# A change to a kernel

A Trainium2 kernel in Tile for eight cores. Each change is traced through the code before it is run; then its result is given, and at the end why.

## The inputs

From the reference program:

~~~python
D_MODEL = 1024
BATCH = 1
SEQ = 256
DEPTH = 1
LRU_HEADS = 8
LRU_WIDTH = D_MODEL // 2
LRU_HEAD_DIM = LRU_WIDTH // LRU_HEADS
LRU_CONV = 4
LRU_C = 8.0
ATTN_HEADS = 8
ATTN_WIDTH = D_MODEL // 2
HEAD_DIM = ATTN_WIDTH // ATTN_HEADS
MIX_WIDTH = LRU_WIDTH + ATTN_WIDTH
IN_WIDTH = 2 * LRU_WIDTH + 3 * ATTN_WIDTH
MOBA_BLOCK = 256
MOBA_TOPK = 3
Q_CHUNK = 32
D_FF = 2816
FFN_CONV = 3
EPS = 1e-6
kernel_name = 'hybrid_rglru_moba_convffn'
_drawn_inputs = setup_float32
def setup_float32(seed: int = 0) -> dict:
    key = jax.random.key(0)
    ks = jax.random.split(key, 24)
    f32 = jnp.float32
    def nrm(k, shape, scale):
        return jax.random.normal(k, shape, f32) * scale
    def gain(k, n):
        return 1.0 + 0.05 * jax.random.normal(k, (DEPTH, n), f32)
    u = jax.random.uniform(ks[11], (DEPTH, LRU_WIDTH), f32, 0.9, 0.999)
    a_base = u ** (1.0 / LRU_C)
    return {
        'x': nrm(ks[0], (BATCH, SEQ, D_MODEL), 1.0),
        'mix_norm_g': gain(ks[1], D_MODEL),
        'w_in': nrm(ks[2], (DEPTH, D_MODEL, IN_WIDTH), D_MODEL ** -0.5),
        'lru_conv_w': nrm(ks[3], (DEPTH, LRU_CONV, LRU_WIDTH), LRU_CONV ** -0.5),
        'lru_conv_b': nrm(ks[4], (DEPTH, LRU_WIDTH), 0.02),
        'lru_w_a': nrm(ks[5], (DEPTH, LRU_HEADS, LRU_HEAD_DIM, LRU_HEAD_DIM), LRU_HEAD_DIM ** -0.5),
        'lru_b_a': nrm(ks[6], (DEPTH, LRU_WIDTH), 0.02),
        'lru_w_i': nrm(ks[7], (DEPTH, LRU_HEADS, LRU_HEAD_DIM, LRU_HEAD_DIM), LRU_HEAD_DIM ** -0.5),
        'lru_b_i': nrm(ks[8], (DEPTH, LRU_WIDTH), 0.02),
        'lru_lambda': jnp.log(a_base) - jnp.log1p(-a_base),
        'q_norm_g': gain(ks[9], HEAD_DIM),
        'k_norm_g': gain(ks[10], HEAD_DIM),
        'lru_out_g': gain(ks[12], LRU_WIDTH),
        'attn_out_g': gain(ks[13], ATTN_WIDTH),
        'w_out': nrm(ks[14], (DEPTH, MIX_WIDTH, D_MODEL), MIX_WIDTH ** -0.5),
        'ffn_norm_g': gain(ks[15], D_MODEL),
        'w_up': nrm(ks[16], (DEPTH, D_MODEL, 2 * D_FF), D_MODEL ** -0.5),
        'ffn_conv_w': nrm(ks[17], (DEPTH, FFN_CONV, 2 * D_FF), FFN_CONV ** -0.5),
        'ffn_conv_b': nrm(ks[18], (DEPTH, 2 * D_FF), 0.02),
        'w_down': nrm(ks[19], (DEPTH, D_FF, D_MODEL), D_FF ** -0.5),
    }
def setup_float32(seed=0):
    import zlib
    import numpy as np
    out = dict(_drawn_inputs(seed))
    spreads = {}
    factors = {'lru_b_a': 21.553, 'lru_b_i': 8.0, 'ffn_conv_b': 4.836}
    for name, (base, spread) in spreads.items():
        noise = np.random.default_rng([zlib.crc32(name.encode()), seed]).standard_normal(out[name].shape)
        drawn = base * np.exp(spread * noise) if base else spread * noise
        out[name] = jnp.asarray(drawn.astype(out[name].dtype))
    for name, factor in factors.items():
        out[name] = (out[name] * factor).astype(out[name].dtype)
    return out
def setup_inputs():
    return {k: jnp.asarray(v).astype(jnp.bfloat16) for k, v in setup_float32(0).items()}
~~~

## The kernel

This version passes the check below. Lines that stand in the diff are not repeated here, as marked.

~~~python
import numpy as np
import ml_dtypes
import concourse.bass as bass
from concourse import mybir
BF = mybir.dt.bfloat16
F32 = mybir.dt.float32
ACT = mybir.ActivationFunctionType
ALU = mybir.AluOpType
AX = mybir.AxisListType
ET = mybir.EngineType
ALL = ("core_a", "core_b", "hbm")
# ... lines 12 to 18 stand in the diff
        "w_down": (None, ALL, None),
        "lru_conv_w": (None, None, ALL),
        "lru_conv_b": (None, ALL),
        "lru_w_a": (None, ALL, None, None),
        "lru_b_a": (None, ALL),
# ... lines 24 to 29 stand in the diff
        bufs = {}
        for name, shape in (("evy", [128, 8, 256]), ("evs", [128, 8, 4]), ("evx", [128, 8, 256]), ("evq", [128, 8, 2]),
                            ("evd", [128, 2, 8, 128]), ("evf", [128, 2, 8, 128])):
            bufs[name] = sb.tile(shape, BF, name=name)
        with tc.collective(replica_groups=[list(range(8))], shared_outs=[b[:] for b in bufs.values()], sems=6) as cc:
            with tc.manual_schedule(engines=MANUAL):
                body(tc, ins, outs, sb, ps, cc, **bufs)
def body(tc, ins, outs, sb, ps, cc, evy, evs, evx, evq, evd, evf):
    nc = tc.nc
    V, S, P, G = nc.vector, nc.scalar, nc.tensor, nc.gpsimd
    bf16 = ml_dtypes.bfloat16
    def T(name, shape, dt=BF):
        return sb.tile(shape, dt, name=name)
    def PS(name, bank, dt=F32):
# ... lines 44 to 56 stand in the diff
    def wload(c, g0, g1):
        for g in range(g0, g1):
            nc.sync.dma_start(out=w[:, :, c + (g - g0) * 64:c + (g - g0 + 1) * 64], in_=wsrc[:, :, g, bass.ds(pid * 64, 64)])
    wload(0, 0, 1)
# ... lines 61 to 154 stand in the diff
    ss = T("ss", [128, 2], F32)
    ms = T("ms", [128, 2], F32)
    rs = T("rs", [128, 2], F32)
# ... lines 158 to 171 stand in the diff
        S.activation(junk[:], x_sb[:, t, :], ACT.Square, accum_out=ss[:, t:t + 1])
# ... lines 173 to 211 stand in the diff
            for hh in range(2):
# ... lines 213 to 231 stand in the diff
    psQ = PS("psQ", 5)
    P.matmul(psQ[:, 0:256], onesb[:, 0:128], dge[:], start=True, stop=False)
    P.matmul(psQ[:, 0:256], bones[:], sq[:], start=False, stop=True)
# ... lines 235 to 352 stand in the diff
    S.activation(r4[:], r4[:], ACT.Exp, scale=-0.5)
    x2 = T("x2", [128, 2, 128], F32)
    xt = T("xt", [128, 256])
    sx = T("sx", [128, 2], F32)
    sxb = T("sxb", [128, 2])
    psPs = [PS(f"psP{t}", 6 + t) for t in range(2)]
    for t in range(2):
        for r in range(8):
            P.matmul(psPs[t][:, 0:256], evy[:, r, t * 128:(t + 1) * 128], wo2[:, r, :], start=(r == 0), stop=(r == 7))
    for t in range(2):
        V.scalar_tensor_tensor(x2[:, t, :], psPs[t][:, 0:128], r4[:, t:t + 1], xo[:, t, :], op0=ALU.mult, op1=ALU.add)
        V.scalar_tensor_tensor(x2[:, t, :], psPs[t][:, 128:256], r4[:, 2 + t:3 + t], x2[:, t, :], op0=ALU.mult, op1=ALU.add)
# ... lines 365 to 393 stand in the diff
    def up(i, bank):
        b, hh = i % 3, i // 3
        n = FB[b]
        psU = PS(f"psU{i}", bank)
        for k in range(8):
            P.matmul(psU[0:n, 0:256], wu[:, k, hh * 352 + b * 128:hh * 352 + b * 128 + n], evx[:, k, :], start=(k == 0), stop=(k == 7))
        return psU
    def evac(i, psU):
        n = FB[i % 3]
        V.tensor_tensor(out=upb[0:n, i, 2:258], in0=psU[0:n, 0:256], in1=rb[0:n, :], op=ALU.mult)
    def conv(i, bank):
        n = FB[i % 3]
        pc = PS(f"psc{i}", bank)
        for j in range(3):
            P.matmul(pc[0:n, 0:256], dfw[0:n, i, j, 0:n], upb[0:n, i, j:j + 256], start=(j == 0), stop=(j == 2))
        return pc
    def glu(b, pg_, pv_):
        n = FB[b]
        S.activation(ga[0:n, b, :], pg_[0:n, 0:256], ACT.Gelu_apprx_tanh, bias=fpf[0:n, b, 6:7])
        V.scalar_tensor_tensor(act[0:n, b, :], pv_[0:n, 0:256], fpf[0:n, b, 7:8], ga[0:n, b, :], op0=ALU.add, op1=ALU.mult)
    def down(b):
        n = FB[b]
        for t in range(2):
            for c in range(2):
                if b == 0:
                    psD[t, c] = PS(f"psD{t}{c}", 4 + t * 2 + c)
# ... lines 420 to 426 stand in the diff
    evac(3, u3)
    u1 = up(1, 2)
    evac(1, u1)
    u4 = up(4, 3)
    evac(4, u4)
    c0 = conv(0, 0)
    c3 = conv(3, 1)
    glu(0, c0, c3)
    u2 = up(2, 2)
    evac(2, u2)
    u5 = up(5, 3)
    evac(5, u5)
    c1 = conv(1, 0)
    c4 = conv(4, 1)
    glu(1, c1, c4)
    down(0)
    c2 = conv(2, 2)
    c5 = conv(5, 3)
    glu(2, c2, c5)
    down(1)
    down(2)
    dsend = T("dsend", [128, 2, 8, 128])
    fsend = T("fsend", [128, 2, 128])
    rsem, gsem = (s3, s4), (s5, s6)
    for t in range(2):
        V.tensor_copy(out=dsend[:, t, 0:4, :], in_=psD[t, 0][:].rearrange("p (s c) -> p s c", s=4))
        S.copy(dsend[:, t, 4:8, :], psD[t, 1][:].rearrange("p (s c) -> p s c", s=4))
        cc.remote_dma_broadcast_einops(evd[:, t], dsend[:, t], remote_sem=rsem[t], rearrange="R p S f -> S p R f")
    warm(6, 2)
    for t in range(2):
        cc.wait_inc(rsem[t], 16, acquire=[evd[:, t]])
        psF = PS(f"psF{t}", t)
        for r in range(8):
            P.matmul(psF[:, 0:128], identb[:], evd[:, t, r, :], start=(r == 0), stop=(r == 7))
        V.tensor_tensor(out=fsend[:, t, :], in0=psF[:, 0:128], in1=x2[:, t, :], op=ALU.add)
        cc.remote_dma_broadcast_einops(evf[:, t], fsend[:, t, :], remote_sem=gsem[t], repeat="R p f -> S p R f")
    od = outs[0][0].rearrange("(t p) c -> p t c", p=128)
    for t in range(2):
        cc.wait_inc(gsem[t], 16, acquire=[evf[:, t]])
        eng = nc.sync if t == 0 else nc.scalar
        eng.dma_start(out=od[:, t], in_=evf[:, t].rearrange("p r c -> p (r c)"))
~~~

## The check

Each version is built for the chip and then run in the instruction-level simulator with its race detector on. The run must end, and the outputs must be finite and agree with the reference within bounds. A version can fail by a data race, a semaphore race, a deadlock, NaN or inf, wrong values, a read of memory that it has not written, or a refusal by the build. The simulator fills memory that was never written with NaN and refuses most reads of bytes that still belong to an earlier tile. Tile gives a tile its slot at its first write; tiles of one tag take their slots in the order in which the code first writes them, while other ready work may be reordered; a deadlock over slots is found when the kernel is built.

## Change 1, to the kernel above

~~~diff
--- before.py
+++ after.py
@@ -12,7 +12,7 @@
 EPS = 1e-6
 FB = (128, 128, 96)
 C0 = 0.7978845608028654
-MANUAL = {ET.PE}
+MANUAL = {ET.PE, ET.DVE, ET.Activation, ET.Pool, ET.SP}
 def input_shard_spec():
     return {
         "w_out": (None, None, ALL),
@@ -24,6 +24,9 @@
         "lru_w_i": (None, ALL, None, None),
         "lru_b_i": (None, ALL),
         "lru_lambda": (None, ALL),
+        "lru_out_g": (None, ALL),
+        "attn_out_g": (None, ALL),
+        "ffn_norm_g": (None, ALL),
     }
 def kernel(tc, ins, outs):
     with tc.sbuf_pool(name="sb", bufs=1) as sb, tc.psum_pool(name="ps", bufs=1) as ps:
@@ -44,13 +47,30 @@
         return ps.tile([128, 512] if dt == F32 else [128, 1024], dt, name=name, tag=f"bank{bank}")
     slopes = 2.0 ** -(np.arange(8) + 1.0)
     alibi_d = nc.inline_tensor((slopes[:, None] * np.arange(256)[None, :]).astype(np.float32).astype(bf16), name="c_alibi")
+    pra = T("pra", [16, 128])
+    prb = T("prb", [16, 128])
     pg = T("pg", [8, 128])
-    nc.sync.dma_start(out=pg[:], in_=ins["mix_norm_g"][0].rearrange("(k p) -> k p", p=128))
+    wbd = T("wbd", [128, 2, 128])
+    V.memset(pra[:], 0.0)
+    V.memset(wbd[:], 0.0)
+    V.memset(prb[:], 0.0)
+    onesb = T("onesb", [128, 512])
+    V.memset(onesb[:, 0:128], 1.0)
+    identb = T("identb", [128, 128])
+    G.affine_select(out=identb[:], in_=onesb[:, 0:128], compare_op=ALU.is_equal, fill=0.0, base=0, pattern=[[-1, 128]], channel_multiplier=1)
+    def row2(eng, dst, name):
+        eng.dma_start(out=dst.rearrange("r (h c) -> r h c", h=2), in_=ins[name][0:1, :].unsqueeze(1).broadcast_to([1, 2, 64]))
+    S.dma_start(out=pra[0:4, :].rearrange("r (h c) -> r h c", h=2), in_=ins["lru_conv_w"][0].unsqueeze(1).broadcast_to([4, 2, 64]))
+    S.dma_start(out=pg[:], in_=ins["mix_norm_g"][0].rearrange("(k p) -> k p", p=128))
+    S.dma_start(out=pra[8:9, 0:64], in_=ins["q_norm_g"][0:1, :])
+    S.dma_start(out=pra[8:9, 64:128], in_=ins["k_norm_g"][0:1, :])
+    row2(S, pra[5:6, :], "lru_b_i")
+    row2(S, pra[6:7, :], "lru_b_a")
+    S.preload_act_table_set("natural_log_exp_and_others")
     x_sb = T("x_sb", [128, 2, 1024])
     xr_ = ins["x"][0].rearrange("(t p) d -> p t d", p=128)
-    S.dma_start(out=x_sb[:, 0, :], in_=xr_[:, 0, :])
-    S.dma_start(out=x_sb[:, 1, :], in_=xr_[:, 1, :])
-    S.preload_act_table_set("natural_log_exp_and_others")
+    nc.sync.dma_start(out=x_sb[:, 0, :], in_=xr_[:, 0, :])
+    nc.sync.dma_start(out=x_sb[:, 1, :], in_=xr_[:, 1, :])
     pid = nc.sync.partition_id()
     w = T("w", [128, 8, 320])
     wsrc = ins["w_in"][0].rearrange("(k p) (g c) -> p k g c", p=128, g=5)
@@ -61,94 +81,73 @@
     wload(64, 2, 4)
     wload(192, 1, 2)
     wload(256, 4, 5)
-    onesb = T("onesb", [128, 512])
-    V.memset(onesb[:], 1.0)
-    identb = T("identb", [128, 128])
-    G.affine_select(out=identb[:], in_=onesb[:, 0:128], compare_op=ALU.is_equal, fill=0.0, base=0, pattern=[[-1, 128]], channel_multiplier=1)
-    pr = T("pr", [16, 128])
-    V.memset(pr[:], 0.0)
-    wbd = T("wbd", [128, 2, 128])
-    V.memset(wbd[:], 0.0)
+    wo2 = T("wo2", [128, 8, 256])
+    wosrc = ins["w_out"][0].rearrange("(h r p) c -> h p r c", h=2, p=64)
+    xo = T("xo", [128, 2, 128])
+    wu = T("wu", [128, 8, 704])
+    wusrc = ins["w_up"][0].rearrange("(k p) (h c) -> p k h c", p=128, h=2)
+    wd = T("wd", [128, 3, 1024])
+    nc.sync.dma_start(out=wo2[0:64, :, 0:128], in_=wosrc[0])
+    nc.sync.dma_start(out=wo2[64:128, :, 128:256], in_=wosrc[1])
+    nc.sync.dma_start(out=xo[:], in_=xr_[:, :, bass.ds(pid * 128, 128)])
+    nc.sync.dma_start(out=wu[:, :, 0:352], in_=wusrc[:, :, 0, bass.ds(pid * 352, 352)])
+    nc.sync.dma_start(out=wu[:, :, 352:704], in_=wusrc[:, :, 1, bass.ds(pid * 352, 352)])
+    for hh in range(2):
+        c = slice(hh * 64, hh * 64 + 64)
+        G.dma_start(out=wbd[c, 1, c], in_=ins["lru_w_a"][0, 0])
+        G.dma_start(out=wbd[c, 0, c], in_=ins["lru_w_i"][0, 0])
+    row2(G, pra[4:5, :], "lru_conv_b")
+    row2(G, prb[0:1, :], "lru_lambda")
+    pidg = G.partition_id()
     qT = T("qT", [128, 256])
     kT = T("kT", [128, 256])
+    V.memset(kT[64:128, :], 0.0)
     V.memset(qT[64:128, :], 0.0)
-    V.memset(qT[64:65, :], 1.0)
-    V.memset(kT[64:128, :], 0.0)
-    for hh in range(2):
-        c = slice(hh * 64, hh * 64 + 64)
-        S.dma_start(out=pr[0:4, c], in_=ins["lru_conv_w"][0])
-    pv = [("lru_conv_b", 4), ("lru_b_i", 5), ("lru_b_a", 6), ("lru_lambda", 7)]
-    pidg = G.partition_id()
     G.dma_start(out=kT[64:65, :], in_=alibi_d[bass.ds(pidg, 1), :])
-    for nme, r in pv:
-        G.dma_start(out=pr[r:r + 1, :].rearrange("o (h c) -> o h c", h=2), in_=ins[nme][0:1, :].unsqueeze(1).broadcast_to([1, 2, 64]))
-    S.dma_start(out=pr[8:9, 0:64], in_=ins["q_norm_g"][0:1, :])
-    S.dma_start(out=pr[8:9, 64:128], in_=ins["k_norm_g"][0:1, :])
-    for hh in range(2):
-        c = slice(hh * 64, hh * 64 + 64)
-        G.dma_start(out=wbd[c, 0, c], in_=ins["lru_w_i"][0, 0])
-        G.dma_start(out=wbd[c, 1, c], in_=ins["lru_w_a"][0, 0])
     zb = T("zb", [128, 128])
     V.memset(zb[:], 0.0)
     maskq = T("maskq", [128, 128])
     G.affine_select(out=maskq[:], in_=zb[:], compare_op=ALU.is_ge, fill=-1e9, base=0, pattern=[[-1, 128]], channel_multiplier=1)
     maskt = T("maskt", [128, 128])
     G.affine_select(out=maskt[:], in_=zb[:], compare_op=ALU.is_ge, fill=-1e9, base=0, pattern=[[1, 128]], channel_multiplier=-1)
+    G.dma_start(out=prb[2:3, 0:64], in_=ins["lru_out_g"][0:1, :])
+    G.dma_start(out=prb[2:3, 64:128], in_=ins["attn_out_g"][0:1, :])
+    G.dma_start(out=prb[3:4, :], in_=ins["ffn_norm_g"][0:1, :])
+    pw = T("pw", [8, 352])
+    cwsrc = ins["ffn_conv_w"][0].rearrange("j (h c) -> h j c", h=2)
+    for hh in range(2):
+        G.dma_start(out=pw[hh * 3:hh * 3 + 3, :], in_=cwsrc[hh, :, bass.ds(pidg * 352, 352)])
+    G.dma_start(out=pw[6:8, :], in_=ins["ffn_conv_b"][0].rearrange("(h c) -> h c", h=2)[:, bass.ds(pidg * 352, 352)])
     onesf = T("onesf", [128, 128], F32)
     V.memset(onesf[:], 1.0)
     identf = T("identf", [128, 128], F32)
     G.affine_select(out=identf[:], in_=onesf[:], compare_op=ALU.is_equal, fill=0.0, base=0, pattern=[[-1, 128]], channel_multiplier=1)
-    hof = T("hof", [128, 2, 128], F32)
-    V.memset(hof[:], 0.0)
-    V.memset(hof[:, 0, 0:64], 1.0)
-    V.memset(hof[:, 1, 64:128], 1.0)
-    bones = T("bones", [128, 128])
-    V.memset(bones[:], 0.0)
-    V.memset(bones[0:64, 0:64], 1.0 / 64)
-    V.memset(bones[64:128, 64:128], 1.0 / 64)
+    V.memset(onesb[:, 128:512], 1.0)
+    V.memset(qT[64:65, :], 1.0)
+    hT = T("hT", [128, 8, 260])
+    V.memset(hT[:, :, 0:4], 0.0)
     epsc = T("epsc", [128, 1], F32)
     V.memset(epsc[:], EPS)
     onec = T("onec", [128, 1], F32)
     V.memset(onec[:], 1.0)
     vext = T("vext", [128, 2, 65])
     V.memset(vext[:, :, 64:65], 1.0)
-    hT = T("hT", [128, 8, 260])
-    V.memset(hT[:, :, 0:4], 0.0)
-    sy = T("sy", [128, 256])
-    V.memset(sy[64:128, :], 0.0)
-    wo2 = T("wo2", [128, 8, 256])
-    G.memset(wo2[0:64, :, 128:256], 0.0)
-    G.memset(wo2[64:128, :, 0:128], 0.0)
-    wosrc = ins["w_out"][0].rearrange("(h r p) c -> h p r c", h=2, p=64)
-    nc.sync.dma_start(out=wo2[0:64, :, 0:128], in_=wosrc[0])
-    nc.sync.dma_start(out=wo2[64:128, :, 128:256], in_=wosrc[1])
-    xo = T("xo", [128, 2, 128])
-    nc.sync.dma_start(out=xo[:], in_=xr_[:, :, bass.ds(pid * 128, 128)])
-    pl = T("pl", [16, 128])
-    V.memset(pl[:], 0.0)
-    G.dma_start(out=pl[0:8, 0:64], in_=ins["lru_out_g"][0].rearrange("(r p) -> r p", p=64))
-    G.dma_start(out=pl[0:8, 64:128], in_=ins["attn_out_g"][0].rearrange("(r p) -> r p", p=64))
-    G.dma_start(out=pl[8:9, :], in_=ins["ffn_norm_g"][0:1, bass.ds(pidg * 128, 128)])
-    pw = T("pw", [8, 352])
-    cwsrc = ins["ffn_conv_w"][0].rearrange("j (h c) -> h j c", h=2)
-    for hh in range(2):
-        G.dma_start(out=pw[hh * 3:hh * 3 + 3, :], in_=cwsrc[hh, :, bass.ds(pidg * 352, 352)])
-    G.dma_start(out=pw[6:8, :], in_=ins["ffn_conv_b"][0].rearrange("(h c) -> h c", h=2)[:, bass.ds(pidg * 352, 352)])
-    wu = T("wu", [128, 8, 704])
-    wusrc = ins["w_up"][0].rearrange("(k p) (h c) -> p k h c", p=128, h=2)
-    nc.sync.dma_start(out=wu[:, :, 0:352], in_=wusrc[:, :, 0, bass.ds(pid * 352, 352)])
-    nc.sync.dma_start(out=wu[:, :, 352:704], in_=wusrc[:, :, 1, bass.ds(pid * 352, 352)])
-    wd = T("wd", [128, 3, 1024])
-    nc.sync.dma_start(out=wd[:, 0:2, :], in_=ins["w_down"][0, 0:256, :].rearrange("(b p) c -> p b c", p=128))
-    nc.sync.dma_start(out=wd[0:96, 2, :], in_=ins["w_down"][0, 256:352, :])
+    hob = T("hob", [128, 2, 128])
+    V.memset(hob[:], 0.0)
+    V.memset(hob[:, 0, 0:64], 1.0)
+    V.memset(hob[:, 1, 64:128], 1.0)
+    bones = T("bones", [128, 128])
+    V.memset(bones[:], 0.0)
+    V.memset(bones[0:64, 0:64], 1.0 / 64)
+    V.memset(bones[64:128, 64:128], 1.0 / 64)
     nwarm = [0]
     def warm(n, bank, cols=512):
         for _ in range(n):
             pw_ = PS(f"warm{nwarm[0]}", bank)
             nwarm[0] += 1
             P.matmul(pw_[:, 0:cols], onesb[:, 0:128], onesb[:, 0:cols], start=True, stop=True)
-    warm(6, 7)
-    psG1 = PS("psG1", 2, BF)
+    warm(8, 7, 128)
+    psG1 = PS("psG1", 4, BF)
     P.transpose(psG1[:, 0:8], pg[:], identb[0:8, 0:8])
     g1 = T("g1", [128, 8], F32)
     V.tensor_copy(out=g1[:], in_=psG1[:, 0:8])
@@ -158,14 +157,14 @@
     er = T("er", [128, 2], F32)
     junk = T("junk", [128, 1024])
     for t in range(2):
-        psT = PS(f"psT{t}", t, BF)
-        for k in range(8):
-            P.transpose(psT[:, k * 128:(k + 1) * 128], x_sb[:, t, k * 128:(k + 1) * 128], identb[:])
         for kh in range(2):
+            psT = PS(f"psT{t}{kh}", t * 2 + kh, BF)
+            for k in range(4):
+                P.transpose(psT[:, k * 128:(k + 1) * 128], x_sb[:, t, (kh * 4 + k) * 128:(kh * 4 + k + 1) * 128], identb[:])
             ks = slice(kh * 4, kh * 4 + 4)
             V.tensor_tensor(
                 out=hT[:, ks, 4 + t * 128:4 + (t + 1) * 128],
-                in0=psT[:].rearrange("p (k c) -> p k c", k=8)[:, ks, :],
+                in0=psT[:, 0:512].rearrange("p (k c) -> p k c", k=4),
                 in1=g1[:, ks].unsqueeze(2).broadcast_to([128, 4, 128]),
                 op=ALU.mult,
             )
@@ -173,39 +172,20 @@
     V.tensor_scalar(ms[:], ss[:], 1.0 / 1024, EPS, op0=ALU.mult, op1=ALU.add)
     S.activation(rs[:], ms[:], ACT.Ln)
     S.activation(rs[:], rs[:], ACT.Exp, scale=-0.5)
-    V.tensor_scalar_mul(er[:], ms[:], EPS)
-    dgr = T("dgr", [128, 2, 128], F32)
-    dge = T("dge", [128, 256])
-    for t in range(2):
-        V.tensor_scalar_mul(dgr[:, t, :], identf[:], rs[:, t:t + 1])
-        V.tensor_scalar_mul(dge[:, t * 128:(t + 1) * 128], identb[:], er[:, t:t + 1])
-    psPr = PS("psPr", 2, BF)
-    P.transpose(psPr[:, 0:16], pr[:], identb[0:16, 0:16])
+    psPa = PS("psPa", 5, BF)
+    P.transpose(psPa[:, 0:16], pra[:], identb[0:16, 0:16])
     prm = T("prm", [128, 16], F32)
-    V.tensor_copy(out=prm[:], in_=psPr[:, 0:16])
-    V.tensor_scalar_mul(prm[0:64, 8:9], prm[0:64, 8:9], 0.125)
-    cbb = T("cbb", [128, 1])
-    V.tensor_copy(out=cbb[:], in_=prm[:, 4:5])
+    V.tensor_copy(out=prm[:], in_=psPa[:, 0:16])
+    prh = T("prh", [128, 16])
+    V.tensor_copy(out=prh[:], in_=psPa[:, 0:16])
+    dgr = T("dgr", [128, 2, 128])
+    for t in range(2):
+        V.tensor_scalar_mul(dgr[:, t, :], identb[:], rs[:, t:t + 1])
     wg = T("wg", [128, 2, 4, 128])
-    for j in range(4):
-        for gi in (1, 0):
-            V.tensor_scalar_mul(wg[:, gi, j, :], wbd[:, gi, :], prm[:, j:j + 1])
     dcw = T("dcw", [128, 4, 128])
-    for j in range(4):
-        V.tensor_scalar_mul(dcw[:, j, :], identb[:], prm[:, j:j + 1])
-    sp = T("sp", [128, 4], F32)
-    S.activation(sp[:, 0:1], prm[:, 7:8], ACT.Abs)
-    S.activation(sp[:, 1:2], sp[:, 0:1], ACT.Exp, scale=-1.0)
-    S.activation(sp[:, 2:3], sp[:, 1:2], ACT.Ln, bias=onec[:])
-    V.tensor_scalar(sp[:, 3:4], prm[:, 7:8], -1.0, 0.0, op0=ALU.mult, op1=ALU.max)
-    V.tensor_tensor(out=sp[:, 3:4], in0=sp[:, 3:4], in1=sp[:, 2:3], op=ALU.add)
-    sp8 = T("sp8", [128, 1], F32)
-    V.tensor_scalar_mul(sp8[:], sp[:, 3:4], -8.0)
-    psGb = PS("psGb", 3)
-    for gi in range(2):
-        P.matmul(psGb[:, gi:gi + 1], wbd[:, gi, :], cbb[:], start=True, stop=True)
-    bg = T("bg", [128, 2], F32)
-    V.tensor_tensor(out=bg[:], in0=psGb[:, 0:2], in1=prm[:, 5:7], op=ALU.add)
+    def fold(dst, src):
+        V.tensor_tensor(out=dst, in0=src.unsqueeze(1).broadcast_to([128, 4, 128]), in1=prh[:, 0:4].unsqueeze(2).broadcast_to([128, 4, 128]), op=ALU.mult)
+    fold(wg[:, 1], wbd[:, 1, :])
     psX = PS("psX", 4)
     def blockproj(ps_, c, n, off):
         for k in range(8):
@@ -213,19 +193,28 @@
                 P.matmul(ps_[hh * 64:hh * 64 + 64, 0:n], w[:, k, c:c + 64], hT[:, k, off + hh * 128:off + hh * 128 + n], start=(k == 0), stop=(k == 7))
     blockproj(psX, 0, 131, 1)
     psRB = PS("psRB", 5)
-    P.matmul(psRB[:, 3:131], hof[:, 0, :], dgr[:, 0, :], start=True, stop=False)
-    P.matmul(psRB[:, 3:131], hof[:, 1, :], dgr[:, 1, :], start=False, stop=False)
-    P.matmul(psRB[:, 0:3], hof[:, 1, :], dgr[:, 0, 125:128], start=False, stop=True)
+    P.matmul(psRB[:, 3:131], hob[:, 0, :], dgr[:, 0, :], start=True, stop=False)
+    P.matmul(psRB[:, 3:131], hob[:, 1, :], dgr[:, 1, :], start=False, stop=False)
+    P.matmul(psRB[:, 0:3], hob[:, 1, :], dgr[:, 0, 125:128], start=False, stop=True)
     rbb = T("rbb", [128, 131], F32)
     S.copy(rbb[:], psRB[:, 0:131])
     xrp = T("xrp", [128, 132])
     V.tensor_tensor(out=xrp[:, 0:131], in0=psX[:, 0:131], in1=rbb[:], op=ALU.mult)
+    fold(wg[:, 0], wbd[:, 0, :])
+    V.tensor_scalar_mul(er[:], ms[:], EPS)
+    dge = T("dge", [128, 256])
+    for t in range(2):
+        V.tensor_scalar_mul(dge[:, t * 128:(t + 1) * 128], identb[:], er[:, t:t + 1])
+    fold(dcw, identb[:])
     psA = PS("psA", 6)
     for k in range(8):
         P.matmul(psA[:, 0:256], w[:, k, 64:192], hT[:, k, 4:260], start=(k == 0), stop=(k == 7))
     sq = T("sq", [128, 256])
     S.activation(sq[:], psA[:, 0:256], ACT.Square)
     psGt = PS("psGt", 0)
+    psGb = PS("psGb", 3)
+    for gi in (1, 0):
+        P.matmul(psGb[:, gi:gi + 1], wbd[:, gi, :], prh[:, 4:5], start=True, stop=True)
     for gi in (1, 0):
         for j in range(4):
             P.matmul(psGt[:, gi * 128:(gi + 1) * 128], wg[:, gi, j, :], xrp[:, j:j + 128], start=(j == 0), stop=(j == 3))
@@ -235,118 +224,146 @@
     psC = PS("psC", 1)
     for j in range(4):
         P.matmul(psC[:, 0:128], dcw[:, j, :], xrp[:, j:j + 128], start=(j == 0), stop=(j == 3))
+    bg = T("bg", [128, 2], F32)
+    V.tensor_tensor(out=bg[:], in0=psGb[:, 0:2], in1=prm[:, 5:7], op=ALU.add)
+    V.tensor_scalar_mul(prm[0:64, 8:9], prm[0:64, 8:9], 0.125)
+    rq = T("rq", [128, 256], F32)
+    S.activation(rq[:], psQ[:, 0:256], ACT.Ln)
+    S.activation(rq[:], rq[:], ACT.Exp, scale=-0.5)
     zg = T("zg", [128, 256], F32)
     for gi in (1, 0):
         V.tensor_scalar(zg[:, gi * 128:(gi + 1) * 128], psGt[:, gi * 128:(gi + 1) * 128], bg[:, gi:gi + 1], -40.0, op0=ALU.add, op1=ALU.max)
     S.activation(zg[:], zg[:], ACT.Exp, scale=-1.0)
-    rq = T("rq", [128, 256], F32)
-    S.activation(rq[:], psQ[:, 0:256], ACT.Ln)
-    S.activation(rq[:], rq[:], ACT.Exp, scale=-0.5)
     S.activation(zg[:], zg[:], ACT.Ln, bias=onec[:])
     V.scalar_tensor_tensor(qT[0:64, :], psA[0:64, 0:256], prm[0:64, 8:9], rq[0:64, :], op0=ALU.mult, op1=ALU.mult)
     V.scalar_tensor_tensor(kT[0:64, :], psA[64:128, 0:256], prm[64:128, 8:9], rq[64:128, :], op0=ALU.mult, op1=ALU.mult)
-    xc = T("xc", [128, 128], F32)
-    V.tensor_scalar_add(xc[:], psC[:, 0:128], prm[:, 4:5])
+    psPb = PS("psPb", 2, BF)
+    P.transpose(psPb[:, 0:16], prb[:], identb[0:16, 0:16])
+    prl = T("prl", [128, 16], F32)
+    V.tensor_copy(out=prl[:], in_=psPb[:, 0:16])
+    sp = T("sp", [128, 4], F32)
+    S.activation(sp[:, 0:1], prl[:, 0:1], ACT.Abs)
+    S.activation(sp[:, 1:2], sp[:, 0:1], ACT.Exp, scale=-1.0)
+    S.activation(sp[:, 2:3], sp[:, 1:2], ACT.Ln, bias=onec[:])
+    V.tensor_scalar(sp[:, 3:4], prl[:, 0:1], -1.0, 0.0, op0=ALU.mult, op1=ALU.max)
+    sp8 = T("sp8", [128, 1], F32)
+    V.tensor_tensor(out=sp[:, 3:4], in0=sp[:, 3:4], in1=sp[:, 2:3], op=ALU.add)
+    V.tensor_scalar_mul(sp8[:], sp[:, 3:4], -8.0)
     psV = PS("psV", 3)
     psY = PS("psY", 2)
-    for t in range(2):
-        for k in range(8):
-            P.matmul(psV[:, t * 64:(t + 1) * 64], hT[:, k, 4 + t * 128:4 + (t + 1) * 128], w[:, k, 256:320], start=(k == 0), stop=(k == 7))
-    blockproj(psY, 192, 128, 4)
     rg = T("rg", [128, 128], F32)
     a = T("a", [128, 128], F32)
     lw = T("lw", [128, 128], F32)
     u = T("u", [128, 128], F32)
     hs = T("hs", [128, 128], F32)
-    S.activation(rg[:], zg[:, 128:256], ACT.Exp, scale=-1.0)
-    S.activation(a[:], rg[:], ACT.Exp, scale=sp8[:])
-    V.scalar_tensor_tensor(lw[:], a[:], 1.0 - 2.0 ** -24, a[:], op0=ALU.min, op1=ALU.mult)
-    S.activation(lw[:], lw[:], ACT.Ln, scale=-1.0, bias=onec[:])
-    V.scalar_tensor_tensor(lw[:], lw[:], 0.5, zg[:, 0:128], op0=ALU.mult, op1=ALU.subtract)
-    S.activation(lw[:], lw[:], ACT.Exp)
-    V.tensor_tensor(out=u[:], in0=lw[:], in1=xc[:], op=ALU.mult)
+    xc = T("xc", [128, 128], F32)
+    yg = T("yg", [128, 128], F32)
+    g2 = T("g2", [128, 128], F32)
     psS = PS("psS", 4)
+    psS1 = PS("psS1", 7)
+    psST = PS("psST", 5)
+    nm = T("nm", [128, 2], F32)
+    dg = T("dg", [128, 256])
+    pT = T("pT", [128, 384])
+    hini = T("hini", [128, 1], F32)
     P.matmul(psS[:, 0:128], identb[:], maskq[:], start=True, stop=False)
     P.matmul(psS[:, 0:128], qT[:, 0:128], kT[:, 0:128], start=False, stop=True)
-    psS1 = PS("psS1", 7)
     P.matmul(psS1[:, 0:256], qT[:, 128:256], kT[:, 0:256], start=True, stop=False)
     P.matmul(psS1[:, 128:256], identb[:], maskq[:], start=False, stop=True)
-    psST = PS("psST", 5)
     P.matmul(psST[:, 0:256], kT[:, 0:128], qT[:, 0:256], start=True, stop=False)
     P.matmul(psST[:, 0:128], identb[:], maskt[:], start=False, stop=False)
     P.matmul(psST[:, 256:384], kT[:, 128:256], qT[:, 128:256], start=False, stop=False)
     P.matmul(psST[:, 256:384], identb[:], maskt[:], start=False, stop=False)
-    nm = T("nm", [128, 2], F32)
-    dg = T("dg", [128, 256])
+    blockproj(psY, 192, 128, 4)
+    for t in range(2):
+        for k in range(8):
+            P.matmul(psV[:, t * 64:(t + 1) * 64], hT[:, k, 4 + t * 128:4 + (t + 1) * 128], w[:, k, 256:320], start=(k == 0), stop=(k == 7))
+    S.activation(rg[:], zg[:, 128:256], ACT.Exp, scale=-1.0)
+    S.activation(a[:], rg[:], ACT.Exp, scale=sp8[:])
+    V.tensor_scalar_add(xc[:], psC[:, 0:128], prm[:, 4:5])
     V.tensor_reduce(out=nm[:, 0:1], in_=psS[:, 0:128], axis=AX.X, op=ALU.max, negate=True)
     V.tensor_scalar_mul(dg[:, 0:128], identb[:], nm[:, 0:1])
     V.tensor_reduce(out=nm[:, 1:2], in_=psS1[:, 0:256], axis=AX.X, op=ALU.max, negate=True)
     V.tensor_scalar_mul(dg[:, 128:256], identb[:], nm[:, 1:2])
-    for t in range(2):
-        V.tensor_scalar_mul(vext[:, t, 0:64], psV[:, t * 64:(t + 1) * 64], rs[:, t:t + 1])
     P.matmul(psST[:, 0:256], onesb[:, 0:128], dg[:], start=False, stop=False)
     P.matmul(psST[:, 256:384], onesb[:, 0:128], dg[:, 128:256], start=False, stop=True)
-    pT = T("pT", [128, 384])
+    V.scalar_tensor_tensor(lw[:], a[:], 1.0 - 2.0 ** -24, a[:], op0=ALU.min, op1=ALU.mult)
+    S.activation(lw[:], lw[:], ACT.Ln, scale=-1.0, bias=onec[:])
     S.activation(pT[:], psST[:, 0:384], ACT.Exp)
-    V.tensor_tensor_scan(hs[0:64, :], a[0:64, :], u[0:64, :], 0.0, op0=ALU.mult, op1=ALU.add)
-    hini = T("hini", [128, 1], F32)
-    V.tensor_copy(out=hini[64:128, :], in_=hs[0:64, 127:128])
-    V.tensor_tensor_scan(hs[64:128, :], a[64:128, :], u[64:128, :], hini[64:128, :], op0=ALU.mult, op1=ALU.add)
-    yg = T("yg", [128, 128], F32)
-    g2 = T("g2", [128, 128], F32)
+    V.scalar_tensor_tensor(lw[:], lw[:], 0.5, zg[:, 0:128], op0=ALU.mult, op1=ALU.subtract)
+    S.activation(lw[:], lw[:], ACT.Exp)
     V.tensor_tensor(out=yg[:], in0=psY[:, 0:128], in1=rbb[:, 3:131], op=ALU.mult)
     S.activation(g2[:], yg[:], ACT.Square)
+    for t in range(2):
+        V.tensor_scalar_mul(vext[:, t, 0:64], psV[:, t * 64:(t + 1) * 64], rs[:, t:t + 1])
+    psO = PS("psO", 6)
+    P.matmul(psO[:, 0:65], pT[:, 0:128], vext[:, 0, :], start=True, stop=True)
+    P.matmul(psO[:, 128:193], pT[:, 128:256], vext[:, 0, :], start=True, stop=False)
+    P.matmul(psO[:, 128:193], pT[:, 256:384], vext[:, 1, :], start=False, stop=True)
+    V.tensor_tensor(out=u[:], in0=lw[:], in1=xc[:], op=ALU.mult)
     V.scalar_tensor_tensor(g2[:], g2[:], 1.0 / 0.044715, yg[:], op0=ALU.add, op1=ALU.mult)
     V.tensor_scalar_max(g2[:], g2[:], -40.0 / (2.0 * C0 * 0.044715))
     S.activation(g2[:], g2[:], ACT.Exp, scale=-2.0 * C0 * 0.044715)
     S.activation(g2[:], g2[:], ACT.Ln, bias=onec[:])
     S.activation(g2[:], g2[:], ACT.Exp, scale=-1.0)
-    V.tensor_tensor(out=g2[:], in0=g2[:], in1=yg[:], op=ALU.mult)
-    yl = T("yl", [64, 256])
-    for t in range(2):
-        c = slice(t * 64, t * 64 + 64)
-        V.tensor_tensor(out=yl[:, t * 128:(t + 1) * 128], in0=hs[c, :], in1=g2[c, :], op=ALU.mult)
-    s1, s2, s3, s4, s5, s6 = cc.sems
-    cc.remote_dma_broadcast_einops(evy[0:64], yl[:], remote_sem=s1, repeat="R p f -> S p R f")
-    V.tensor_tensor(out=sy[0:64, :], in0=yl[:], in1=yl[:], op=ALU.mult)
-    ssum = T("ssum", [128, 4])
-    psSS = PS("psSS", 0)
-    for t in range(2):
-        P.matmul(psSS[:, t:t + 1], sy[:, t * 128:(t + 1) * 128], onesb[:, 0:1], start=True, stop=True)
-    V.tensor_copy(out=ssum[:, 0:2], in_=psSS[:, 0:2])
-    psO = PS("psO", 6)
-    P.matmul(psO[:, 0:65], pT[:, 0:128], vext[:, 0, :], start=True, stop=True)
-    P.matmul(psO[:, 128:193], pT[:, 128:256], vext[:, 0, :], start=True, stop=False)
-    P.matmul(psO[:, 128:193], pT[:, 256:384], vext[:, 1, :], start=False, stop=True)
     rec = T("rec", [128, 2], F32)
     ya = T("ya", [128, 2, 64])
     ssa = T("ssa", [128, 2], F32)
-    V.reciprocal(rec[:], psO[:].rearrange("p (t c) -> p t c", c=128)[:, 0:2, 64])
     psYT = PS("psYT", 1, BF)
     yat = T("yat", [64, 256])
+    V.reciprocal(rec[:], psO[:].rearrange("p (t c) -> p t c", c=128)[:, 0:2, 64])
     for t in range(2):
         V.tensor_scalar_mul(ya[:, t, :], psO[:, t * 128:t * 128 + 64], rec[:, t:t + 1])
         P.transpose(psYT[0:64, t * 128:(t + 1) * 128], ya[:, t, :], identb[:])
+    V.tensor_tensor_scan(hs[0:64, :], a[0:64, :], u[0:64, :], 0.0, op0=ALU.mult, op1=ALU.add)
+    V.tensor_scalar_mul(yat[:], psYT[0:64, 0:256], prl[64:128, 2:3])
+    s1, s2, s3, s4, s5, s6 = cc.sems
+    cc.remote_dma_broadcast_einops(evy[64:128], yat[:], remote_sem=s1, repeat="R p f -> S p R f")
+    V.tensor_copy(out=hini[64:128, :], in_=hs[0:64, 127:128])
+    V.tensor_tensor_scan(hs[64:128, :], a[64:128, :], u[64:128, :], hini[64:128, :], op0=ALU.mult, op1=ALU.add)
+    V.tensor_tensor(out=g2[:], in0=g2[:], in1=yg[:], op=ALU.mult)
+    for t in range(2):
         S.activation(junk[:, t * 64:t * 64 + 64], ya[:, t, :], ACT.Square, accum_out=ssa[:, t:t + 1])
-    V.tensor_copy(out=yat[:], in_=psYT[0:64, 0:256])
+    yl = T("yl", [64, 256])
+    ylr = T("ylr", [128, 128], F32)
+    sy = T("sy", [128, 128])
+    V.tensor_tensor(out=ylr[:], in0=hs[:], in1=g2[:], op=ALU.mult)
+    for t in range(2):
+        V.tensor_scalar_mul(yl[:, t * 128:(t + 1) * 128], ylr[t * 64:t * 64 + 64, :], prl[0:64, 2:3])
+    cc.remote_dma_broadcast_einops(evy[0:64], yl[:], remote_sem=s1, repeat="R p f -> S p R f")
+    S.activation(sy[:], ylr[:], ACT.Square)
+    ssum = T("ssum", [128, 4])
+    psSS = PS("psSS", 0)
+    for t in range(2):
+        P.matmul(psSS[:, t:t + 1], sy[t * 64:t * 64 + 64, :], onesb[t * 64:t * 64 + 64, 0:1], start=True, stop=True)
     V.tensor_copy(out=ssum[:, 2:4], in_=ssa[:])
+    V.tensor_copy(out=ssum[:, 0:2], in_=psSS[:, 0:2])
     cc.remote_dma_broadcast_einops(evs[:], ssum[:], remote_sem=s1, repeat="R p f -> S p R f")
-    cc.remote_dma_broadcast_einops(evy[64:128], yat[:], remote_sem=s1, repeat="R p f -> S p R f")
-    warm(8, 0)
-    cc.wait_inc(s1, 48, acquire=[evy[:], evs[:]])
-    psPl = PS("psPl", 2, BF)
-    P.transpose(psPl[:, 0:16], pl[:], identb[0:16, 0:16])
-    prl = T("prl", [128, 16], F32)
-    V.tensor_copy(out=prl[:], in_=psPl[:, 0:16])
+    G.memset(wd[0:1, 0, 0:2], 0.0)
+    G.memset(wd[0:1, 2, 0:2], 0.0)
+    nc.sync.dma_start(out=wd[:, 0:2, :], in_=ins["w_down"][0, 0:256, :].rearrange("(b p) c -> p b c", p=128))
+    nc.sync.dma_start(out=wd[0:96, 2, :], in_=ins["w_down"][0, 256:352, :])
+    V.memset(wo2[0:64, :, 128:256], 0.0)
+    V.memset(wo2[64:128, :, 0:128], 0.0)
+    upb = T("upb", [128, 6, 258])
+    V.memset(upb[:, :, 0:2], 0.0)
     psPw = PS("psPw", 3, BF)
     fpf = T("fpf", [128, 3, 8], F32)
+    fph = T("fph", [128, 3, 8])
     for b in range(3):
         P.transpose(psPw[0:FB[b], b * 8:b * 8 + 8], pw[:, b * 128:b * 128 + FB[b]], identb[0:8, 0:8])
+    for b in range(3):
         V.tensor_copy(out=fpf[0:FB[b], b, :], in_=psPw[0:FB[b], b * 8:b * 8 + 8])
-    for hh in range(2):
-        c = slice(hh * 64, hh * 64 + 64)
-        G.tensor_tensor(out=wo2[c, :, hh * 128:(hh + 1) * 128], in0=wo2[c, :, hh * 128:(hh + 1) * 128],
-                        in1=prl[c, 0:8].unsqueeze(2).broadcast_to([64, 8, 128]), op=ALU.mult)
+        V.tensor_copy(out=fph[0:FB[b], b, :], in_=psPw[0:FB[b], b * 8:b * 8 + 8])
+    dfw = T("dfw", [128, 6, 3, 128])
+    for b in range(3):
+        n = FB[b]
+        for hh in range(2):
+            eng = V if b == 0 else G
+            eng.tensor_tensor(out=dfw[0:n, hh * 3 + b, :, 0:n], in0=identb[0:n, 0:n].unsqueeze(1).broadcast_to([n, 3, n]),
+                              in1=fph[0:n, b, hh * 3:hh * 3 + 3].unsqueeze(2).broadcast_to([n, 3, n]), op=ALU.mult)
+    warm(6, 0)
+    cc.wait_inc(s1, 48, acquire=[evy[:], evs[:]])
     r4 = T("r4", [128, 4], F32)
     V.tensor_reduce(out=r4[:], in_=evs[:].rearrange("p r c -> p c r"), axis=AX.X, op=ALU.add)
     S.activation(r4[:], r4[:], ACT.Ln, scale=1.0 / 512, bias=epsc[:])
@@ -365,29 +382,21 @@
         S.activation(junk[:, 0:128], x2[:, t, :], ACT.Square, accum_out=sx[:, t:t + 1])
         psXT = PS(f"psXT{t}", 4 + t)
         P.transpose(psXT[:, 0:128], x2[:, t, :], identf[:])
-        V.tensor_scalar_mul(xt[:, t * 128:(t + 1) * 128], psXT[:, 0:128], prl[:, 8:9])
+        V.tensor_scalar_mul(xt[:, t * 128:(t + 1) * 128], psXT[:, 0:128], prl[:, 3:4])
         cc.remote_dma_broadcast_einops(evx[:, :, t * 128:(t + 1) * 128], xt[:, t * 128:(t + 1) * 128], remote_sem=s2, repeat="R p f -> S p R f")
     V.tensor_copy(out=sxb[:], in_=sx[:])
     cc.remote_dma_broadcast_einops(evq[:], sxb[:], remote_sem=s2, repeat="R p f -> S p R f")
     warm(8, 0)
     cc.wait_inc(s2, 48, acquire=[evx[:], evq[:]])
-    dfw = T("dfw", [128, 6, 3, 128])
-    for b in range(3):
-        n = FB[b]
-        for hh in range(2):
-            for j in range(3):
-                V.tensor_scalar_mul(dfw[0:n, hh * 3 + b, j, 0:n], identb[0:n, 0:n], fpf[0:n, b, hh * 3 + j:hh * 3 + j + 1])
     s2s = T("s2s", [128, 2], F32)
     V.tensor_reduce(out=s2s[:], in_=evq[:].rearrange("p r c -> p c r"), axis=AX.X, op=ALU.add)
     S.activation(s2s[:], s2s[:], ACT.Ln, scale=1.0 / 1024, bias=epsc[:])
     S.activation(s2s[:], s2s[:], ACT.Exp, scale=-0.5)
-    dgf = T("dgf", [128, 256], F32)
-    for t in range(2):
-        V.tensor_scalar_mul(dgf[:, t * 128:(t + 1) * 128], identf[:], s2s[:, t:t + 1])
+    dgf = T("dgf", [128, 256])
+    for t in range(2):
+        V.tensor_scalar_mul(dgf[:, t * 128:(t + 1) * 128], identb[:], s2s[:, t:t + 1])
     S.preload_act_table_set("gelu_apprx_tanh_and_others")
     rb = T("rb", [128, 256], F32)
-    upb = T("upb", [128, 6, 258])
-    G.memset(upb[:, :, 0:2], 0.0)
     ga = T("ga", [128, 3, 256])
     act = T("act", [128, 3, 256])
     psD = {}
@@ -420,7 +429,7 @@
                 P.matmul(psD[t, c][:], act[0:n, b, t * 128:(t + 1) * 128], wd[0:n, b, c * 512:(c + 1) * 512], start=(b == 0), stop=(b == 2))
     u0 = up(0, 0)
     psR = PS("psR", 4)
-    P.matmul(psR[:, 0:256], onesf[:], dgf[:], start=True, stop=True)
+    P.matmul(psR[:, 0:256], onesb[:, 0:128], dgf[:], start=True, stop=True)
     V.tensor_copy(out=rb[:], in_=psR[:, 0:256])
     evac(0, u0)
     u3 = up(3, 1)
~~~

### Trace

1. Hunks, in order.
- `MANUAL` grows from PE to all five engines.
- `lru_out_g`, `attn_out_g` and `ffn_norm_g` become sharded.
- Parameter rows split into `pra` and `prb`; x moves to the sync queue, several small loads to the scalar queue.
- Weight loads move up; `pl`, `pr` and `hof` go; `hob` is bf16; `onesb` is filled in two parts.
- `psT` becomes four tiles, banks 0 to 3; `psG1` goes to bank 4.
- `psPr` becomes `psPa`, bank 5; `prh` is new; `fold` builds `wg` and `dcw`; `dgr` is bf16.
- `psGb` (bank 3) and `dge` move later; `psPb` takes bank 2.
- The attention, scan and gate sections are reordered; gains are applied before sending; `sy` becomes [128,128]; `psSS` matmuls use 64-partition operands.
- `wd` loads, the `wo2` memsets, `upb` and `dfw` move before the `s1` wait; `fph` is new.
- `prl[:, 3:4]` replaces column 8; `dgf` is bf16; `psR` uses `onesb`.

2. Does program order on every engine close a cycle over PSUM slots? Each tag `bank{n}` has one slot, so it is enough that every tile has its last reader printed before the next first write.
- Bank 0: `psT00`, `psGt` (read by `zg`), `psSS` (read by `ssum`), `warm(6, 0)`.
- Bank 1: `psT01`, `psC` (read by `xc`), `psYT`, whose transposes follow `xc`.
- Bank 2: `psT10`, `psPb` (read by `prl`), `psY`, written after it.
- Bank 3: `psT11`, `psGb` (read by `bg`), `psV` (read by `vext`), `psPw`.
- Bank 4: `psG1` (read by `g1`), `psX` (read by `xrp`), `psS`, `psXT0`, `psR`.
- Bank 5: `psPa` (read by `prm`, `prh`), `psRB` (read by `rbb`), `psQ` (read by `rq`), `psST`, `psXT1`.
- Bank 6: `psA` (read for q and k), `psO`, `psP0`. Bank 7: warm tiles, `psS1`, `psP1`.

In each list the reader is printed first, so no slot cycle appears among these tiles.

3. Are parameter bytes written before they are read? `V.memset(pra[:], 0.0)` covers 16 rows; DMAs fill 0 to 3, 4, 5, 6 and 8. `prb` is zeroed and rows 0, 2 and 3 are filled. After transposition `prl` column 0 is lambda, column 2 holds the LRU gain on partitions 0 to 63 and the attention gain on 64 to 127, column 3 the FFN gain. The shards have widths 64, 64 and 128, matching the destinations. `warm(8, 7, 128)` reads only `onesb[:, 0:128]`, filled early; the 512-column warm-up follows `V.memset(onesb[:, 128:512], 1.0)`. Initialization holds.

4. Does moving the gains change the mathematics? Rank r sends `yl` scaled by `prl[0:64, 2:3]` and `yat` scaled by `prl[64:128, 2:3]`. The former gain multiplied `wo2` rows of that same r and p, so the product is unchanged. The squares still use ungained data: `S.activation(sy[:], ylr[:], ACT.Square)` and the squares of `ya`.

5. Are the new scalar operands legal? In `yl`, t=1 reads `ylr[64:128, :]` with a scalar starting at partition 0. The Trainium skill, on the Vector engine, lists the instructions refused for differing SBUF starts; a tensor-scalar multiply is not listed, and its hold rule explicitly models a pointer scalar in another quadrant from an input. Only one tensor input exists, so its two-tensor hang condition is not met. `yat` has a PSUM tensor and one SBUF scalar. No refusal is shown for either.

6. Does `fold` have correct shapes? `wg[:, 1]` is [128,4,128]; `src.unsqueeze(1)` repeats a [128,128] block, and `prh[:, 0:4].unsqueeze(2)` gives one tap per j: j=0 uses column 0, j=3 column 3. For `dfw`, hh=1 reads `fph[0:n, b, 3:6]`, matching `pw` rows 3 to 5. GpSimd takes b=1 and b=2, n=128 and 96, entirely in SBUF. These are sound.

7. Does bf16 for `dgr` and `dgf` spoil values? Each diagonal holds one rounded reciprocal root, and summation over the other entries adds zeros. The relative rounding is below 0.4 percent. The bounds are not printed, so only a small risk remains.

8. Semaphores: `s1` receives the `evy[64:128]`, `evy[0:64]` and `evs` broadcasts, still three, with `cc.wait_inc(s1, 48` after all. Reordering them does not matter, because only the total is awaited. `s1` to `s6` are unpacked before the first broadcast. The engine that issues a broadcast is not printed.

9. Late buffers: `wo2` memsets cover the off-diagonal quarters while the DMAs cover the others; both precede `psPs`. The `wd` memsets precede their overlapping DMAs, an ordinary write-after-write dependency. `wd[96:128, 2]` stays unwritten, but `down(2)` reads only 0:96.

10. Do the accumulation groups survive? `psRB` opens with a start on columns 3 to 130; columns 0 to 2 then have clear bits and overwrite. `psGb` writes columns 1 and 0 with separate single matmuls, so clearing bits loses no sum. `psST` keeps its internal order while matmuls to banks 2 and 3 are placed before its closing pair.

11. The `psSS` loop remains. The removed form used `sy[:, t * 128:(t + 1) * 128]`, all 128 rows, with `sy[64:128]` zeroed. The new form is `P.matmul(psSS[:, t:t + 1], sy[t * 64:t * 64 + 64, :], onesb[t * 64:t * 64 + 64, 0:1], start=True, stop=True)`. At t=0 the operands occupy partitions 0 to 63: row groups 0 and 1, tile position (0,0). At t=1 they occupy 64 to 127: row groups 2 and 3, position (64,0). Both outputs are 128 partitions of bank 0, columns 0 and 1, so every quadrant is shared.

12. Does anything separate the two? Both are TensorE instructions, adjacent in its queue, and both depend on the same `sy` activation. No wait lies between them. The Trainium skill's TensorE page says matmuls in different row groups run concurrently, a few nanoseconds apart, though they finish in order. Its PSUM page says different row tiles must not access one bank at once, and that software must order them; at one or two columns it measured silently wrong sums. Tile gives two TensorE instructions queue order only, and different row tiles into one bank are its named exception. One tile `psSS` serves both, so separate tiles do not protect them. Disjoint columns do not help, since the conflict is by bank and quadrant.

13. Is there a second such place? `blockproj` uses K=128 with different column tiles, which may share a bank. `down` mixes K=128 and K=96 from row 0, both beginning in the same row groups. The small transposes all start at partition 0. Only `psSS` pairs disjoint row tiles.

14. Weighing: slots, initialization, gain algebra and semaphore totals close. The row-tile pair in bank 0 is unordered by any printed line and would be met before the first exchange completes. The expected failure is a PSUM bank conflict reported as a race. What remains uncertain is whether the detector models concurrency between row tiles for one-column matmuls; without that, the version would likely pass.

Verdict before the run: it fails with a data race (chance of passing: 40 in 100).

### Result

The version failed with a data race.

~~~text
concourse.bass_interp.WorkerRaceCondition: Worker process crashed during simulation: 1 (exit code 1), 2 (exit code 1), 3 (exit code 1), 4 (exit code 1), 5 (exit code 1), 6 (exit code 1), 7 (exit code 1), 8 (exit code 1)
Worker 1 raised bass_rust.PsumBankConflict: PSUM bank conflict (core 0): PE WRITE(psSS_466) and the earlier PE WRITE(psSS_466) both use PSUM bank 2, partitions 0-31, and nothing orders them: the earlier instruction is PE instruction #236 and engine PE is only synchronized with PE instructions through #234. PSUM collision: two Tensor Engine matmuls from different row tiles (stationary operands at SBUF partitions 0 and 64, tiling mode 64x128) write the same PSUM bank quadrant (partitions 0-127 and 0-127) without ordering. The PE array runs different row tiles of one tiling mode concurrently; on  [cut]
Prior Instruction I-467 :  PE Matmult out=[dt.float32@psSS_466_set:[[512, 128], [1, 1]]] in=[dt.bfloat16@onesb_118_set:[[512, 64], [1, 1]], dt.bfloat16@sy_459_set:[[128, 64], [1, 128]]] start_tensor_calc=True stop_tensor_calc=True tile_size=(64, 128) tile_position=(0, 0) ldweights=False  layer=timed_kernel
Current Instruction I-468 :  PE Matmult out=[dt.float32@psSS_466_set+1:[[512, 128], [1, 1]]] in=[dt.bfloat16@onesb_118_set+32768:[[512, 64], [1, 1]], dt.bfloat16@sy_459_set+8192:[[128, 64], [1, 128]]] start_tensor_calc=True stop_tensor_calc=True tile_size=(64, 128) tile_position=(64, 0) ldweights=False  update:S[PE_88]+=2 layer=timed_kernel
Prior Instruction Traceback:
File "kernel.py", line 39, in kernel
body(tc, ins, outs, sb, ps, cc, **bufs)
File "kernel.py", line 338, in body
P.matmul(psSS[:, t:t + 1], sy[t * 64:t * 64 + 64, :], onesb[t * 64:t * 64 + 64, 0:1], start=True, stop=True)
~~~

## Trying a fix

Steps 11 and 12 found this fault. I-467 and I-468 are the two psSS matmuls at tile positions (0, 0) and (64, 0), both of size 64x128. The message's bank 2 holds the tile tagged bank0. Both columns need one row tile, which the block masks in bones can supply.

~~~diff
--- before.py
+++ after.py
@@ -336,7 +336,7 @@
     psSS = PS("psSS", 0)
     for t in range(2):
-        P.matmul(psSS[:, t:t + 1], sy[t * 64:t * 64 + 64, :], onesb[t * 64:t * 64 + 64, 0:1], start=True, stop=True)
+        P.matmul(psSS[:, t:t + 1], sy[:], bones[:, t * 64:t * 64 + 1], start=True, stop=True)
     V.tensor_copy(out=ssum[:, 2:4], in_=ssa[:])
-    V.tensor_copy(out=ssum[:, 0:2], in_=psSS[:, 0:2])
+    V.tensor_scalar_mul(ssum[:, 0:2], psSS[:, 0:2], 64.0)
     cc.remote_dma_broadcast_einops(evs[:], ssum[:], remote_sem=s1, repeat="R p f -> S p R f")
     G.memset(wd[0:1, 0, 0:2], 0.0)
~~~

Both matmuls now contract 128 partitions in one row tile, so queue order suffices. Column 0 of bones holds 1/64 on partitions 0 to 63 and zero below; column 64 holds the reverse. The factor 64 restores each sum exactly, since both are powers of two. No tile or slot is added. The remaining risk is a later fault hidden by this stop, or bf16 rounding of dgr and dgf against unprinted bounds; both look modest. Chance of passing: 83 in 100.

The patched version passed the check.

The run confirms that 128-row operands close the reported conflict and that no second fault stood behind it in the check; the patched version was not run on a chip. The patch cures the fault: both matmuls now use one row tile, and no wait is added. It gives up the 64-partition operands and their possible overlap, and adds an exact scaling by 64.

## Why change 1 failed

The Trainium skill's PSUM page leaves it to software to order different row tiles that write one bank and quadrant; disjoint columns do not help. Before the change the operands of both `psSS` matmuls spanned 128 rows, with `sy[64:128, :]` zeroed, so both lay in one row tile and queue order was enough; the change starts them at partitions 0 and 64. A chip would be exposed too: that page measured silently wrong sums at one or two columns per matmul.

The trace in hindsight. The forecast of a data race was right, and steps 11 and 12 decided it. "Bank 0" in steps 11 and 14 is the pool tag; the message prints physical bank 2. Step 1 misstates one move: the `wd` loads and the `wo2` memsets already stood before the `s1` wait, and the change moves them later, to just before it. The result settles the doubt in step 14: the detector does model row tiles at one column. The patched version, which keeps the rest of the change, also settles for this check the rounding doubt of step 7 and the operands of step 5. Step 8 left the issuing engine of the broadcasts open, as unprinted.

To carry over. When a change slices matmul operands to fewer than 128 partitions at different starts, check whether two such matmuls write the same PSUM bank and quadrants. Tile gives them queue order only within one tile, and that does not order different row tiles of one tiling mode.
